# A change to a kernel

A Trainium2 kernel in raw Bass. Each change is traced through the code before it is run; then its result is given, and at the end why.

## The inputs

From the reference program:

~~~python
D_MODEL = 1024
BATCH = 1
SEQ = 1024
DEPTH = 1
DEC_BATCH = 8
DEC_SEQ = 16
PAST_LEN = 512
CHUNK = 64
N_HEADS = 8
HEAD_DIM = 64
ATTN_WIDTH = N_HEADS * HEAD_DIM
LRU_WIDTH = D_MODEL - ATTN_WIDTH
LRU_BLOCKS = 8
LRU_BLOCK_DIM = LRU_WIDTH // LRU_BLOCKS
CONV_W = 4
RGLRU_C = 8.0
D_FF = 4 * D_MODEL
Q_BLOCK = 128
EPS = 1e-6
ATTN_SCALE = 1.0 / math.sqrt(HEAD_DIM)
SPLITS = (ATTN_WIDTH, 2 * ATTN_WIDTH, 3 * ATTN_WIDTH, 3 * ATTN_WIDTH + N_HEADS,
          3 * ATTN_WIDTH + N_HEADS + LRU_WIDTH)
IN_WIDTH = 3 * ATTN_WIDTH + N_HEADS + 2 * LRU_WIDTH
kernel_name = "hymba_fox_rglru_streaming_step"
_drawn_inputs = setup_inputs
def setup_inputs(seed: int = 0) -> dict:
    key = jax.random.key(seed)
    ks = jax.random.split(key, 32)
    f32 = jnp.float32
    nrm = lambda k, shape, s: jax.random.normal(k, shape, f32) * s
    u = jax.random.uniform(ks[14], (DEPTH, LRU_WIDTH), f32, 0.9, 0.999)
    return {
        "x_prompt": nrm(ks[0], (BATCH, SEQ, D_MODEL), 1.0),
        "x_sample": nrm(ks[1], (DEC_BATCH, DEC_SEQ, D_MODEL), 1.0),
        "cache_k": nrm(ks[2], (DEPTH, DEC_BATCH, PAST_LEN, N_HEADS, HEAD_DIM), 1.0),
        "cache_v": nrm(ks[3], (DEPTH, DEC_BATCH, PAST_LEN, N_HEADS, HEAD_DIM), 1.0),
        "cache_logf": jax.nn.log_sigmoid(3.0 + nrm(ks[4], (DEPTH, DEC_BATCH, PAST_LEN, N_HEADS), 1.0)),
        "state_h": nrm(ks[5], (DEPTH, DEC_BATCH, LRU_WIDTH), 0.5),
        "state_conv": nrm(ks[6], (DEPTH, DEC_BATCH, CONV_W - 1, LRU_WIDTH), 1.0),
        "ln1": 1.0 + nrm(ks[7], (DEPTH, D_MODEL), 0.02),
        "w_in": nrm(ks[8], (DEPTH, D_MODEL, IN_WIDTH), D_MODEL ** -0.5),
        "b_f": 3.0 + nrm(ks[9], (DEPTH, N_HEADS), 0.5),
        "q_gain": 1.0 + nrm(ks[10], (DEPTH, HEAD_DIM), 0.02),
        "k_gain": 1.0 + nrm(ks[11], (DEPTH, HEAD_DIM), 0.02),
        "conv_w": nrm(ks[12], (DEPTH, CONV_W, LRU_WIDTH), CONV_W ** -0.5),
        "conv_b": nrm(ks[13], (DEPTH, LRU_WIDTH), 0.02),
        "w_gate_a": nrm(ks[15], (DEPTH, LRU_BLOCKS, LRU_BLOCK_DIM, LRU_BLOCK_DIM), LRU_BLOCK_DIM ** -0.5),
        "b_gate_a": nrm(ks[16], (DEPTH, LRU_WIDTH), 0.1),
        "w_gate_x": nrm(ks[17], (DEPTH, LRU_BLOCKS, LRU_BLOCK_DIM, LRU_BLOCK_DIM), LRU_BLOCK_DIM ** -0.5),
        "b_gate_x": nrm(ks[18], (DEPTH, LRU_WIDTH), 0.1),
        "lru_lambda": jnp.log(u) - jnp.log1p(-u),
        "g_attn_out": 1.0 + nrm(ks[19], (DEPTH, ATTN_WIDTH), 0.02),
        "g_lru_out": 1.0 + nrm(ks[20], (DEPTH, LRU_WIDTH), 0.02),
        "w_out": nrm(ks[21], (DEPTH, D_MODEL, D_MODEL), D_MODEL ** -0.5),
        "ln2": 1.0 + nrm(ks[22], (DEPTH, D_MODEL), 0.02),
        "w_up": nrm(ks[23], (DEPTH, D_MODEL, D_FF), D_MODEL ** -0.5),
        "w_down": nrm(ks[24], (DEPTH, D_FF, D_MODEL), D_FF ** -0.5),
    }
def setup_inputs(seed=0):
    import zlib
    import numpy as np
    out = dict(_drawn_inputs(seed))
    spreads = {}
    factors = {'q_gain': 5.587, 'k_gain': 2.759, 'g_attn_out': 5.538, 'g_lru_out': 5.747, 'ln2': 3.722}
    for name, (base, spread) in spreads.items():
        noise = np.random.default_rng([zlib.crc32(name.encode()), seed]).standard_normal(out[name].shape)
        drawn = base * np.exp(spread * noise) if base else spread * noise
        out[name] = __import__('jax').numpy.asarray(drawn.astype(out[name].dtype))
    for name, factor in factors.items():
        out[name] = (out[name] * factor).astype(out[name].dtype)
    return out
~~~

## The kernel

This version passes the check below. Parts that the changes do not touch are left out, as marked.

~~~python
from contextlib import ExitStack
import numpy as np
import concourse.bass as bass
from concourse import mybir
F32 = mybir.dt.float32
F32R = mybir.dt.float32r
BF16 = mybir.dt.bfloat16
ALU = mybir.AluOpType
ACT = mybir.ActivationFunctionType
AX_X = mybir.AxisListType.X
P = 128
D = 1024
SEQ = 1024
DEC_B = 8
DEC_T = 16
# ... lines 16 to 44 left out
SPAN = 4 * P
STEPS = 24
HI_PAIR = 13
def attention_step(s):
    return (s % 2, 0, s // 2) if s < 8 else (s % 2, 1, (s - 8) // 2)
def streaming_step(nc, x_prompt, x_sample, cache_k, cache_v, cache_logf, state_h, state_conv, ln1, w_in, b_f,
# ... lines 51 to 55 left out
    def sem(name):
        return ctx.enter_context(nc.semaphore(name))
# ... lines 58 to 70 left out
    pt = sb(over, "pt", [P, 6, SPAN])
# ... lines 72 to 92 left out
    cmask = sb(front, "cmask", [P, P], BF16)
    ident_b = sb(front, "ident_b", [P, P], BF16)
# ... lines 95 to 155 left out
    v_last = sb(last_values, "v_last", [P, 4, SPAN])
    last_values.close()
    tr = sb(lru, "tr", [P, T_ALL])
    decay = sb(lru, "decay", [P, T_ALL])
    ti = sb(lru, "ti", [P, T_ALL])
    xpad = sb(lru, "xpad", [P, 3 + SEQ])
    spad = sb(lru, "spad", [P, DEC_B, 3 + DEC_T])
    gate_w = sb(lru, "gate_w", [P, 2, P])
    ah = sb(lru, "ah", [P, DEC_B])
    xc = sb(lru, "xc", [P, T_ALL])
    gy = sb(lru, "gy", [P, T_ALL])
    lru.close()
    front.close()
    out = ExitStack()
    wa_last = sb(out, "wa_last", [P, 2, D], F32R)
    wr = sb(out, "wr", [P, LC, 2, D], F32R)
    x_e = sb(out, "x_e", [P, 2, KC, P])
    sq = sb(out, "sq", [P, KC, P])
    ssq = sb(out, "ssq", [P, 2, P])
    ln2_b = sb(out, "ln2_b", [P, KC, P])
    ms2 = sb(out, "ms2", [P, 2, 2])
    rs2 = sb(out, "rs2", [P, 2, 2])
    wa = sb(out, "wa", [P, LC - 1, 2, D], F32R)
    kept = raw[0:36, 3, 0:LW]
    out.close()
    mlp = ExitStack()
    wu_hi = sb(mlp, "wu_hi", [P, 2, KC, P], F32R)
    wu_lo = sb(mlp, "wu_lo", [P, 2, KC, P], F32R)
    u1_hi = sb(mlp, "u1_hi", [P, 7, GN], F32R)
    u1_lo = sb(mlp, "u1_lo", [P, 7, GN], F32R)
    u2_hi = sb(mlp, "u2_hi", [P, 7, P], F32R)
    u2_lo = sb(mlp, "u2_lo", [P, 7, P], F32R)
    u8_hi = sb(mlp, "u8_hi", [P, 2, P], F32R)
    u8_lo = sb(mlp, "u8_lo", [P, 2, P], F32R)
    up = sb(mlp, "up", [P, 4, GN])
    wd_hi = sb(mlp, "wd_hi", [P, 7, SPAN], F32R)
    wd_lo = sb(mlp, "wd_lo", [P, 7, SPAN], F32R)
    mlp.close()
    psum = ctx.enter_context(nc.psum_tensor("psum", [P, 8, 512], F32))
    c_dram = nc.dram_tensor("c_scratch", [H, 2, SEQ], F32).ap()
    den_dram = nc.dram_tensor("den_scratch", [PAIRS, 4, 2, SPAN], F32).ap()
    share_dram = nc.dram_tensor("share_scratch", [PAIRS, 4, SPAN], F32).ap()
    x_landed = [sem(f"x_landed{i}") for i in range(3)]
    small_in = sem("small_in")
    ln1_in = sem("ln1_in")
    wf_in = sem("wf_in")
    consts_built = sem("consts_built")
    consts_ready = sem("consts_ready")
    x_squared = sem("x_squared")
    x_mean = sem("x_mean")
    x_rstd = sem("x_rstd")
    x_normed = sem("x_normed")
    x_turned = sem("x_turned")
    h_hi_ready = sem("h_hi_ready")
    h_lo_ready = sem("h_lo_ready")
    rows_turned = sem("rows_turned")
    wf_split = sem("wf_split")
    f_done = sem("f_done")
    f_copied = sem("f_copied")
    f_turned = sem("f_turned")
    wf_ready = sem("wf_ready")
    params_copied = sem("params_copied")
    l_abs = sem("l_abs")
    l_exp = sem("l_exp")
    logf_ready = sem("logf_ready")
    c_turned = sem("c_turned")
    c_own_ready = sem("c_own_ready")
    c_scanned = sem("c_scanned")
    c_split = sem("c_split")
    c_saved = sem("c_saved")
    c_past_ready = sem("c_past_ready")
    operands_set = sem("operands_set")
    raw_in = [sem(f"raw_in{i}") for i in range(4)]
    w_hi, w_lo = sem("w_hi"), sem("w_lo")
    pair_proj, pair_sq, v_done = sem("pair_proj"), sem("pair_sq"), sem("v_done")
    s4_ready, rs4_ready, qk_ready, qk_turned = sem("s4_ready"), sem("rs4_ready"), sem("qk_ready"), sem("qk_turned")
    hi_done, lo_done = sem("hi_done"), sem("lo_done")
    dup_in = [sem("dup_in0"), sem("dup_in1")]
    c_rows_in, shift_zeroed = sem("c_rows_in"), sem("shift_zeroed")
    k_out = [sem(f"k_out{i}") for i in range(3)]
# ... lines 236 to 241 stand in the diff
    q_blocks_ready = sem("q_blocks_ready")
    kc_in = [sem(f"kc_in{i}") for i in range(2)]
    vc_in, vk_in = sem("vc_in"), sem("vk_in")
    kc_turned, kts_a, kts_b = sem("kc_turned"), sem("kts_a"), sem("kts_b")
    s_scores, s_top, s_exp = sem("s_scores"), sem("s_top"), sem("s_exp")
    s_turned, s_pta, s_ptb, s_pv, s_out = sem("s_turned"), sem("s_pta"), sem("s_ptb"), sem("s_pv"), sem("s_out")
    s_shared, s_back = sem("s_shared"), sem("s_back")
    proj_done, gate_done, gw_in, gates_free = sem("proj_done"), sem("gate_done"), sem("gw_in"), sem("gates_free")
    xr_copied, gate_read, decays_ready, xc_ready = sem("xr_copied"), sem("gate_read"), sem("decays_ready"), sem("xc_ready")
    one_minus_a2, root_ready, mix_ready = sem("one_minus_a2"), sem("root_ready"), sem("mix_ready")
    ln2_in = sem("ln2_in")
    xe_in = [sem("xe_in0"), sem("xe_in1")]
    mix_sq, mix_ssq, mix_sums, mix_ms, mix_rs = sem("mix_sq"), sem("mix_ssq"), sem("mix_sums"), sem("mix_ms"), sem("mix_rs")
    wo_rounded, wo_ready, lru_spent = sem("wo_rounded"), sem("wo_ready"), sem("lru_spent")
    xc_spent, wo_pooled = sem("xc_spent"), sem("wo_pooled")
    early_hi, early_lo = sem("early_hi"), sem("early_lo")
    mix_hi, mix_lo, out_done = sem("mix_hi"), sem("mix_lo"), sem("out_done")
    x1_ready, x1_sq, x1_ms, x1_rs = sem("x1_ready"), sem("x1_sq"), sem("x1_ms"), sem("x1_rs")
    h2_ready, h2_turned, h2_hi, h2_lo = sem("h2_ready"), sem("h2_turned"), sem("h2_hi"), sem("h2_lo")
    up_done, up_read, up_squared, u_ready = sem("up_done"), sem("up_read"), sem("up_squared"), sem("u_ready")
    down_done, y_added = sem("down_done"), sem("y_added")
    wu_rounded, wu_ready, wd_rounded, wd_ready = sem("wu_rounded"), sem("wu_ready"), sem("wd_rounded"), sem("wd_ready")
    u_rounded, u_combined, wd_combined = sem("u_rounded"), sem("u_combined"), sem("wd_combined")
    wu1_ready = sem("wu1_ready")
    late_ready, x1_parted, y_joined = sem("late_ready"), sem("x1_parted"), sem("y_joined")
    dve_step = sem("dve_step")
    act_step = sem("act_step")
    stored = sem("stored")
    kept_turned = sem("kept_turned")
    kept_copied = sem("kept_copied")
    SMALL = 1 + 6 + 1 + 1 + 1 + 1 + 2 + KP
    def flat(ap):
        return ap.rearrange("a b d -> (a b) d")
    xp_rows = flat(x_prompt)
    xs_rows = flat(x_sample)
    def x_rows(t):
        return xp_rows[t * P:(t + 1) * P, :] if t < SEQ // P else xs_rows[:, :]
    w_in_k = w_in[0].rearrange("(k p) n -> p k n", p=P)
    V_LRU = 4 * PAIRS
    RAW_LRU = 32 * PAIRS
    RAW_OUT = RAW_LRU + 16 * LC
    RAW_MLP = RAW_OUT + 16
    RAW_DOWN = RAW_LRU + 48
    U_A11, U_A12, U_A22, U_S2, U_S4, U_S3, U_S1 = range(7)
    W_B11, W_T1, W_B21, W_B22, W_T2, W_T3, W_T4 = range(7)
    PRODUCTS = 31
    PAIR_AT = (0, 7, 14, 24)
    TILE8_AT = 21
    PAIR_TILES = ((0, 3), (1, 4), (2, 5), (6, 7))
    PAIR_ADDS = (2, 2, 1, 1, 1, 2, 1)
    ADDS_OF = PAIR_ADDS * 3 + (2, 1, 1) + PAIR_ADDS
    ADDS = sum(ADDS_OF)
    def adds_of(n):
        return sum(ADDS_OF[:n])
    LAST_TILES = (0, 3, 1, 4, 2, 5, 6, 7, 8)
    def product_bank(n):
        return 3 + n % 5
    def up_bank(m):
        return m % 3
    def two_banks(b):
        return psum[:, b:b + 2, :].rearrange("p a n -> p (a n)")
    def head_rows(hp):
        return slice(hp * DH, (hp + 1) * DH)
    SHIFT_ROWS = (slice(96, 100), slice(32, 36))
    DECAY_ROWS = (slice(64, 66), slice(0, 2))
    def turned_banks(t):
        if t == NT - 1:
            return 0, 1, slice(0, P)
        return (2, 3, slice(t * P, (t + 1) * P)) if t < 4 else (0, 1, slice((t - 4) * P, (t - 3) * P))
    def past_bank(b):
        return (4 if b < 4 else 2) + b % 2
    S_SCORES = 0
    def last_piece(p):
        return 4 if p < PAIRS - 1 else 5
    def weights_bank(g):
        return 6 if g == 0 else 0
    def sample_out_bank(g):
        return 7 if g == 0 else 0
    def lru_banks(c):
        return ((4, 5, 3), (2, 6, 1), (0, 7)) if c == 0 else ((0, 1, 2), (3, 4, 5), (6, 7))
    EARLY = 3
    def out_banks(t, half):
        if t == 0:
            return ((0, 6), (1, 7))[half]
        if t == 1:
            return ((2, 0), (3, 1))[half]
        return ((4, 0), (2, 1))[half]
    SUMS, KEPT, H2 = 5, 3, 6
    def out_block(j):
        if j < LC - 1:
            return wa[:, j]
        return wa_last if j < LC else wr[:, j - LC]
    def wo_hi(j):
        return out_block(j)[:, 0, :]
    def wo_lo(j):
        return out_block(j)[:, 1, :]
    def wo_raw(j):
        if j < LC:
            return 2 + j % 2, RAW_LRU + 16 * (j // 2) + 16
        return j - LC, RAW_OUT + 16 if j < LC + 2 else RAW_LRU + 48
    BOUND_ORDER = [("b", 0, 0), ("b", 0, 1), ("b", 0, 2), ("b", 0, 3), ("s", 0, 0),
                   ("b", 1, 0), ("b", 1, 1), ("b", 1, 2), ("b", 1, 3), ("b", 0, 4), ("s", 1, 0),
                   ("b", 1, 4), ("b", 0, 5), ("b", 1, 5), ("b", 0, 6), ("b", 1, 6), ("b", 0, 7), ("b", 1, 7),
                   ("s", 0, 1), ("s", 1, 1)]
    BOUND_AFTER = {(0, 2): ("b", 0, 0), (0, 3): ("b", 0, 1), (1, 0): ("b", 0, 3), (1, 1): ("s", 0, 0), (1, 2): ("b", 1, 0),
                   (1, 3): ("b", 1, 1), (1, 4): ("s", 1, 0), (0, 5): ("b", 0, 4), (1, 5): ("b", 1, 4), (0, 6): ("b", 1, 5),
                   (1, 6): ("b", 0, 6), (0, 7): ("b", 1, 6), (1, 7): ("b", 0, 7)}
    def bounds_before(hp, t):
        return BOUND_ORDER.index(("b", hp, t))
    def shift_after(hp, qc):
        return BOUND_ORDER.index(("s", hp, qc)) + 1
    def bounds_issued(hp, t):
        return sum(kind == "b" for kind, _, _ in BOUND_ORDER[:bounds_before(hp, t) + 1])
    def bound_bank(hp, t):
        if t < 4:
            return 6 + (5 * hp + t) % 2
# ... lines 358 to 363 stand in the diff
    class Steps:
        def __init__(self, eng, s):
            self.eng, self.s, self.n, self.base = eng, s, 0, 0
        def did(self, ins):
            ins.then_inc(self.s, 1)
            self.n += 1
        def link(self, ins):
            self.did(ins)
            self.eng.wait_ge(self.s, self.base + self.n)
        def enter(self, i, per, before):
            self.base, self.n = before + i * per, 0
        def leave(self, per, before, times):
            assert self.n == per, (self.n, per)
            self.base, self.n = 0, before + per * times
    with nc.allow_non_contiguous_dma(reason="narrow columns of small arrays"), nc.Block() as block:
        @block.sync
        def _(sp):
            n_stored = 0
            def store(dst, src):
                nonlocal n_stored
                sp.dma_start(dst, src).then_inc(stored, 16)
                n_stored += 1
            sp.dma_start(x_in[:, 0, :], x_rows(0)).then_inc(x_landed[0], 16)
            sp.dma_start(ln1_b[:], ln1.to_broadcast([P, D])).then_inc(ln1_in, 16)
            sp.dma_start(x_in[:, 1, :], x_rows(1)).then_inc(x_landed[1], 16)
            sp.dma_start(x_in[:, 2, :], x_rows(2)).then_inc(x_landed[2], 16)
            sp.dma_start(rows[R_CONVW:R_CONVW + CW, :], conv_w[0]).then_inc(small_in, 16)
            for r, a in ((R_CONVB, conv_b), (R_BGA, b_gate_a), (R_BGX, b_gate_x), (R_LAM, lru_lambda),
                         (R_GAO, g_attn_out), (R_GLO, g_lru_out)):
                sp.dma_start(rows[r:r + 1, :], a).then_inc(small_in, 16)
            sp.dma_start(rows[R_H0:R_H0 + DEC_B, :], state_h[0]).then_inc(small_in, 16)
            sp.dma_start(rows[R_CONV:ROWS, :], state_conv[0].rearrange("b j c -> (b j) c")).then_inc(small_in, 16)
            sp.dma_start(bf_b[:], b_f.to_broadcast([P, H])).then_inc(small_in, 16)
            sp.dma_start(kgain[:], k_gain.to_broadcast([P, DH])).then_inc(small_in, 16)
            for hp in range(2):
                sp.dma_start(qgain[hp * DH:(hp + 1) * DH, :], q_gain.rearrange("a d -> d a")).then_inc(small_in, 16)
            sp.dma_start(wf_raw[:], w_in_k[:, :, F_COL:F_COL + H]).then_inc(wf_in, 16)
            for kt in range(KP):
                sp.dma_start(cl[:, kt, :].rearrange("p (b h) -> p b h", b=DEC_B),
                             cache_logf[0, :, kt * P:(kt + 1) * P, :].rearrange("b p h -> p b h")).then_inc(small_in, 16)
            def pair_weights(p, j):
                for kk in range(2):
                    sp.dma_start(raw[:, j, kk * PW3:(kk + 1) * PW3].rearrange("p (a n) -> p a n", a=3),
                                 w_in[0, (2 * j + kk) * P:(2 * j + kk + 1) * P, 0:3 * AW].rearrange(
                                     "p (a n) -> p a n", a=3)[:, :, p * P:(p + 1) * P]).then_inc(raw_in[j], 16)
            for t in range(3, NT):
                sp.wait_ge(x_turned, 2 * (t - 3) + 2)
                sp.dma_start(x_in[:, t % 3, :], x_rows(t)).then_inc(x_landed[t % 3], 16)
            for j in range(4):
                pair_weights(0, j)
            def past_keys(p, b):
                sp.dma_start(k_c[:, b % 2, :, :], cache_k[0, b, :, 2 * p:2 * p + 2, :].rearrange(
                    "(t p) h d -> p t (h d)", p=P)).then_inc(kc_in[b % 2], 16)
            def past_values(p, g):
                for b in range(4):
                    src = cache_v[0, 4 * g + b, :, 2 * p:2 * p + 2, :].rearrange("(t p) h d -> p t (h d)", p=P)
                    if g == 0:
                        sp.dma_start(v_c[:, b, :, :], src).then_inc(vc_in, 16)
                    else:
                        sp.dma_start(kts[:, b, :].rearrange("p (t n) -> p t n", t=KP), src).then_inc(vk_in, 16)
            def lru_weights(c, u):
                at = (XR_COL, YG_COL)[u] + c * P
                sp.dma_start(raw[:, u, :].rearrange("p (k n) -> p k n", k=KC),
                             w_in_k[:, :, at:at + P]).then_inc(raw_in[u], 16)
            def gates(c):
                for g, w in enumerate((w_gate_a, w_gate_x)):
                    for b in range(2):
                        sp.dma_start(gate_w[b * DH:(b + 1) * DH, g, b * DH:(b + 1) * DH],
                                     w[0, 2 * c + b]).then_inc(gw_in, 16)
            sp.wait_ge(logf_ready, 1)
            for t in range(NT - 1):
                store(logf_prompt[0, 0, t * P:(t + 1) * P, :], l_f[:, t * H:(t + 1) * H])
            store(logf_sample[0].rearrange("b t h -> (b t) h"), l_f[:, (NT - 1) * H:NT * H])
            def keys_out(p, t):
                sp.wait_ge(qk_ready, NT * p + t + 1)
                rows_of = k_prompt[0, 0, t * P:(t + 1) * P] if t < NT - 1 else k_sample[0].rearrange("b t h d -> (b t) h d")
                sp.dma_start(rows_of[:, 2 * p:2 * p + 2, :],
                             qk[:, t % 3, P:2 * P].rearrange("p (h d) -> p h d", h=2)).then_inc(k_out[t % 3], 16)
            def decay_rows(p):
                for hp in range(2):
# ... lines 444 to 580 left out
            for t in range(2, 5):
                load_next(t)
            sp.wait_ge(kept_copied, 1)
            store(h_prompt[0, :, :], kept[0:1, :])
            store(h_sample[0, :, :], kept[1:9, :])
            store(conv_prompt[0, 0, :, :], kept[9:12, :])
            store(conv_sample[0].rearrange("b j c -> (b j) c"), kept[12:36, :])
            for t in range(5, NT):
                load_next(t)
            sp.wait_ge(stored, 16 * n_stored)
            down_weights(0)
            with sp.Fori(0, NFB - 1) as i:
                sp.wait_ge(wu_ready, i + 1)
                up_weights(i + 1, 0)
                sp.wait_ge(wu1_ready, i + 1)
                up_weights(i + 1, 1)
                sp.wait_ge(wd_ready, 7 * i + 7)
                down_weights(i + 1)
            def y_out(t):
                rows_of = y_prompt[0, t * P:(t + 1) * P, :] if t < NT - 1 else y_sample.rearrange("b t d -> (b t) d")
                store(rows_of.rearrange("p (k n) -> p k n", k=KC), mix[:, :, t * P:(t + 1) * P])
            for i, t in enumerate(LAST_TILES):
                sp.wait_ge(y_added, 1 + ADDS * (NFB - 1) + 2 * i + 2)
                y_out(t)
            sp.wait_ge(stored, 16 * n_stored)
        @block.gpsimd
        def _(pool):
            n = Steps(pool, consts_built)
            n.link(nc.gpsimd.memset(ident[:], 0.0))
            n.link(nc.gpsimd.affine_select(ident[:], ident[:], [[-1, P]], ALU.not_equal, 1.0, base=0, channel_multiplier=1))
            n.link(nc.gpsimd.memset(neg_half[:], -0.5))
            nc.gpsimd.memset(ones_col[:], 1.0).then_inc(consts_ready, 1)
            for t in range(NT):
                pool.wait_ge(x_mean, t + 1)
                nc.gpsimd.tensor_tensor(x_rs[:, t:t + 1], x_ms[:, t:t + 1], neg_half[:, 0:1], ALU.pow).then_inc(x_rstd, 1)
            n.link(nc.gpsimd.memset(ones_w[:], 1.0))
            n.link(nc.gpsimd.memset(c_past[:], 0.0))
            n.link(nc.gpsimd.memset(build2[:], 0.0))
            n.link(nc.gpsimd.affine_select(build2[:], build2[:], [[-1, P]], ALU.is_ge, MASKED, base=0, channel_multiplier=1))
            n.link(nc.gpsimd.tensor_copy(cmask[:], build2[:]))
            n.link(nc.gpsimd.tensor_copy(ident_b[:], ident[:]))
            n.link(nc.gpsimd.memset(block_of[:], 1.0))
            n.link(nc.gpsimd.affine_select(block_of[:], block_of[:], [[-DEC_T, DEC_B]], ALU.is_ge, 0.0, base=0,
                                           channel_multiplier=1))
            n.link(nc.gpsimd.affine_select(block_of[:], block_of[:], [[DEC_T, DEC_B]], ALU.is_ge, 0.0,
                                           base=DEC_T - 1, channel_multiplier=-1))
            n.link(nc.gpsimd.memset(neg_eye[:], 0.0))
            n.link(nc.gpsimd.affine_select(neg_eye[:], neg_eye[:], [[-1, 4]], ALU.not_equal, -1.0, base=0,
                                           channel_multiplier=1))
            n.link(nc.gpsimd.memset(ones_s[:], 1.0))
            n.link(nc.gpsimd.memset(dens[:, 0, 0:P], 0.0))
            for hp in range(2):
                n.link(nc.gpsimd.memset(QA[head_rows(1 - hp), hp, :].bitcast(F32), 0.0))
                n.link(nc.gpsimd.memset(KA[head_rows(1 - hp), hp, :].bitcast(F32), 0.0))
                n.link(nc.gpsimd.memset(QA[DECAY_ROWS[hp], hp, :].bitcast(F32), 1.0))
                nc.gpsimd.memset(KA[SHIFT_ROWS[hp], hp, :].bitcast(F32), 1.0).then_inc(operands_set, 1)
            pool.wait_ge(operands_set, 2)
            er = build[:, :].rearrange("p (a g h q) -> p a g h q", a=PAIRS, g=DEC_B, h=2)
            n.link(nc.gpsimd.memset(build[:], 0.0))
            for r in range(2):
                n.link(nc.gpsimd.affine_select(er, er, [[-2, PAIRS], [-8, DEC_B], [-1, 2], [0, DEC_T]], ALU.not_equal,
                                               1.0, base=-64 * r, channel_multiplier=1))
            n.link(nc.gpsimd.tensor_copy(e_row[:].rearrange("p a m -> p (a m)"), build[:]))
            for g in range(2):
                for hp, fill in enumerate((-(2.0 ** 50), 2.0 ** 50)):
                    v = build[:, hp * P:(hp + 1) * P].rearrange("p (b t) -> p b t", b=DEC_B)
                    n.link(nc.gpsimd.memset(build[:, hp * P:(hp + 1) * P], 0.0))
                    n.link(nc.gpsimd.affine_select(v, v, [[-32, DEC_B], [-1, DEC_T]], ALU.is_ge, fill,
                                                   base=P * g - DEC_T * hp, channel_multiplier=1))
                    n.link(nc.gpsimd.affine_select(v, v, [[32, DEC_B], [0, DEC_T]], ALU.is_ge, fill,
                                                   base=DEC_T * (hp + 1) - 1 - P * g, channel_multiplier=-1))
                n.link(nc.gpsimd.tensor_tensor(build[:, 0:P], build[:, 0:P], build[:, P:2 * P], ALU.mult))
                nc.gpsimd.tensor_copy(smask[:, g, :], build[:, 0:P]).then_inc(consts_ready, 1)
                pool.wait_ge(consts_ready, 2 + g)
            for p in range(PAIRS):
                if p >= 1:
                    pool.wait_ge(st_done, STEPS * p)
                    for hp in range(2):
                        nc.gpsimd.memset(QA[SHIFT_ROWS[hp], hp, :].bitcast(F32), 0.0).then_inc(shift_zeroed, 1)
                        pool.wait_ge(shift_zeroed, 2 * p - 1 + hp)
# ... lines 661 to 666 stand in the diff
            pool.wait_ge(proj_done, 6 * LC)
            pool.wait_ge(mix_shared, PAIRS)
            nc.gpsimd.tensor_copy(h_hi[:, 0:LC, 0:EARLY * P], mix[:, 0:LC, 0:EARLY * P]).then_inc(early_hi, 1)
            pool.wait_ge(early_hi, 1)
            for j in (LC, LC + 1):
                pool.wait_ge(raw_in[wo_raw(j)[0]], wo_raw(j)[1])
                nc.gpsimd.tensor_scalar(wo_hi(j), raw[:, wo_raw(j)[0], :], param[:, j - LC, R_GLO:R_GLO + 1], None,
                                        ALU.mult).then_inc(wo_pooled, 1)
                pool.wait_ge(wo_pooled, j - LC + 1)
            def mix_rstd(t):
                pool.wait_ge(mix_ms, t + 1)
                nc.gpsimd.tensor_tensor(rs2[:, t % 2, :], ms2[:, t % 2, :], neg_half[:, 0:2], ALU.pow).then_inc(mix_rs, 1)
            mix_rstd(0)
            for t in range(NT):
                if t < NT - 1:
                    mix_rstd(t + 1)
                pool.wait_ge(x1_ms, t + 1)
                nc.gpsimd.tensor_tensor(x_rs[:, t:t + 1], x_ms[:, t:t + 1], neg_half[:, 0:1], ALU.pow).then_inc(x1_rs, 1)
            def combined(ins, s, value):
                ins.then_inc(s, 1)
                pool.wait_ge(s, value)
            def t1(b):
                for k in range(2):
                    pool.wait_ge(raw_in[2 + k], RAW_DOWN + 16 * b + 16)
                combined(nc.gpsimd.tensor_tensor(raw[:, 2, SPAN:], raw[:, 2, SPAN:], raw[:, 2, 0:SPAN], ALU.subtract),
                         wd_combined, 4 * b + 1)
            def combine_early(b):
                a11, a12, a21, a22 = up[:, 0, :], up[:, 1, :], up[:, 2, :], up[:, 3, :]
                b11, b21, first, b22 = raw[:, 2, 0:SPAN], raw[:, 3, 0:SPAN], raw[:, 2, SPAN:], raw[:, 3, SPAN:]
                pool.wait_ge(u_ready, 4 * b + 2)
                combined(nc.gpsimd.tensor_tensor(a22, a21, a22, ALU.add), u_combined, 8 * b + 1)
                pool.wait_ge(wd_ready, 7 * b + 4)
                combined(nc.gpsimd.tensor_tensor(b22, b22, first, ALU.subtract), wd_combined, 4 * b + 2)
                combined(nc.gpsimd.tensor_tensor(a21, a11, a21, ALU.subtract), u_combined, 8 * b + 2)
                combined(nc.gpsimd.tensor_tensor(a11, a22, a11, ALU.subtract), u_combined, 8 * b + 3)
                combined(nc.gpsimd.tensor_tensor(a12, a12, a11, ALU.subtract), u_combined, 8 * b + 4)
                combined(nc.gpsimd.tensor_tensor(b11, b22, b11, ALU.subtract), wd_combined, 4 * b + 3)
                combined(nc.gpsimd.tensor_tensor(b21, b21, b22, ALU.subtract), wd_combined, 4 * b + 4)
            def late_lo(b, n, lo, hi, src):
                pool.wait_ge(u_rounded, 9 * b + n)
                combined(nc.gpsimd.tensor_tensor(lo, src, hi.bitcast(F32), ALU.subtract), late_ready, 5 * b + n - 4)
            def combine_late(b):
                a11, a12, a21, a22 = up[:, 0, 0:P], up[:, 1, 0:P], up[:, 0, P:2 * P], up[:, 1, P:2 * P]
                late_lo(b, 5, u2_lo[:, U_A11:U_A12 + 1, :], u2_hi[:, U_A11:U_A12 + 1, :], up[:, 0:2, 0:P])
                late_lo(b, 6, u2_lo[:, U_A22, :], u2_hi[:, U_A22, :], a22)
                combined(nc.gpsimd.tensor_tensor(a22, a21, a22, ALU.add), u_combined, 8 * b + 5)
                combined(nc.gpsimd.tensor_tensor(a21, a11, a21, ALU.subtract), u_combined, 8 * b + 6)
                combined(nc.gpsimd.tensor_tensor(a11, a22, a11, ALU.subtract), u_combined, 8 * b + 7)
                combined(nc.gpsimd.tensor_tensor(a12, a12, a11, ALU.subtract), u_combined, 8 * b + 8)
                late_lo(b, 7, u8_lo[:], u8_hi[:], up[:, 0:2, 2 * P:GN])
                late_lo(b, 8, u2_lo[:, U_S3:U_S1 + 1, :], u2_hi[:, U_S3:U_S1 + 1, :], up[:, 0:2, P:2 * P])
                late_lo(b, 9, u2_lo[:, U_S2:U_S4 + 1, :], u2_hi[:, U_S2:U_S4 + 1, :], up[:, 0:2, 0:P])
            def up_lo(b):
                pool.wait_ge(wu_rounded, 2 * b + 2)
                combined(nc.gpsimd.tensor_tensor(wu_lo[:, 1, :, :].rearrange("p k n -> p (k n)"), raw[:, 1, :],
                                                 wu_hi[:, 1, :, :].rearrange("p k n -> p (k n)").bitcast(F32),
                                                 ALU.subtract), wu1_ready, b + 1)
            t1(0)
            combine_early(0)
            with pool.Fori(0, NFB - 2) as b:
                up_lo(b + 1)
                combine_late(b)
                t1(b + 1)
                combine_early(b + 1)
            up_lo(NFB - 1)
            combine_late(NFB - 2)
            last = NFB - 1
            for i, (lo, hi, src) in enumerate((
                    (u2_lo[:, U_A11:U_A12 + 1, :], u2_hi[:, U_A11:U_A12 + 1, :], up[:, 0:2, 0:P]),
                    (u2_lo[:, U_S3:U_S1 + 1, :], u2_hi[:, U_S3:U_S1 + 1, :], up[:, 0:2, P:2 * P]),
                    (u8_lo[:], u8_hi[:], up[:, 0:2, 2 * P:GN]))):
                pool.wait_ge(u_rounded, 9 * last + 3 + i)
                nc.gpsimd.tensor_tensor(lo, src, hi.bitcast(F32), ALU.subtract).then_inc(late_ready, 1)
        @block.scalar
        def _(act):
            a = Steps(act, act_step)
            def turn_hi(t):
                for b in range(2):
                    act.wait_ge(x_turned, 2 * t + b + 1)
                    nc.scalar.copy(h_hi[:, 4 * b:4 * b + 4, t * P:(t + 1) * P],
# ... lines 747 to 807 left out
            def pair_act(p):
# ... lines 809 to 840 left out
                def exp(s):
                    act.wait_ge(st_done, STEPS * p + s + 1)
                    if s >= 6:
                        act.wait_ge(den_done, 6 * p + (s - 6) // 4 + 1)
                    a0, a1 = step_queries(s)
                    nc.scalar.activation(pt[:, s % 6, 0:a1 - a0], psum[:, 2 + s % 2, 0:a1 - a0],
                                         ACT.Exp).then_inc(exp_done, 1)
# ... lines 848 to 853 left out
                for s in range(STEPS):
# ... lines 855 to 1593 left out
        def _(pe):
# ... lines 1595 to 1633 left out
            def turn_forgets():
# ... lines 1635 to 1639 left out
                for kt in range(KP):
                    nc.tensor.transpose(psum[0:64, 0, kt * P:(kt + 1) * P], cl[:, kt, :], ident[:])
# ... lines 1642 to 1644 left out
            def turn_past(p, b):
# ... lines 1646 to 1649 left out
                elif b == 4:
                    pe.wait_ge(exp_done, STEPS * (p + 1))
                elif b not in (1, 5):
                    pe.wait_ge((kts_a, kts_b)[b % 2], 4 * p + b // 2)
                for kt in range(KP):
                    last = nc.tensor.transpose(psum[:, past_bank(b), kt * P:(kt + 1) * P], k_c[:, b % 2, kt, :], ident[:])
                last.then_inc(kc_turned, 1)
            def score_streams(p, g):
# ... lines 1658 to 1668 left out
                nc.tensor.matmul(new, ident_b[:], smask[:, g, :], start=False, stop=False)
# ... lines 1670 to 1678 left out
            def turn_stream_probs(p, g):
# ... lines 1680 to 1684 left out
                for kt in range(KP):
                    nc.tensor.transpose(psum[:, bank, kt * P:(kt + 1) * P], probs[:, g, kt * P:(kt + 1) * P], ident[:])
                nc.tensor.transpose(psum[:, bank + 1, 0:P], probs[:, g, PAST:KEYS], ident[:]).then_inc(s_turned, 1)
            def stream_values(p, g):
# ... lines 1689 to 1693 left out
                for kt in range(KP):
                    for b in range(4):
                        past = kts if p < PAIRS - 1 else v_last
                        values = v_c[:, b, kt, :] if g == 0 else past[:, b, kt * P:(kt + 1) * P]
                        last = nc.tensor.matmul(psum[b * 32:(b + 1) * 32, bank, 0:P],
                                                pts[:, kt * P + b * 32:kt * P + (b + 1) * 32], values,
                                                start=False, stop=kt == KP - 1)
# ... lines 1701 to 1708 left out
                if i == 1:
                    score_streams(p, 1)
                    turn_stream_probs(p, 0)
                if i == 2:
                    stream_values(p, 0)
                    turn_stream_probs(p, 1)
                if i == 3:
                    turn_back(p, 0)
                    stream_values(p, 1)
                if i == last_piece(p):
                    turn_back(p, 1)
            def pair_pe(p):
                def project(t, amid):
                    if t >= 2:
                        pe.wait_ge(qk_ready, NT * p + t - 1)
                        pe.wait_ge(v_done, NT * p + t - 1)
                    for part in range(4):
                        last = split_product(
                            psum[:, 4 + t % 2, 0:PW3],
                            lambda k: h_hi[:, 2 * part + k, tile(t)], lambda k: h_lo[:, 2 * part + k, tile(t)],
                            lambda k: wp_hi[:, 2 * part + k, :], lambda k: wp_lo[:, 2 * part + k, :], 2, part == 0, part == 3)
                        if part < 3:
                            amid(t, part)
                    last.then_inc(pair_proj, 1)
                def turn_qk(t):
                    pe.wait_ge(qk_ready, NT * p + t + 1)
                    if t == 4 and p >= 1:
                        pe.wait_ge(s_out, 2 * p)
                    if t == 6:
                        pe.wait_ge(hi_done, HI_PAIR * p + 8)
                    if t == NT - 1:
                        pe.wait_ge(hi_done, HI_PAIR * p + 12)
                        pe.wait_ge(lo_done, NT * p + 8)
                    qb, kb, _ = turned_banks(t)
                    at = slice((t % 4) * P, (t % 4 + 1) * P)
                    nc.tensor.transpose(psum[:, qb, at], qk[:, t % 3, 0:P], ident[:])
                    nc.tensor.transpose(psum[:, kb, at], qk[:, t % 3, P:2 * P], ident[:]).then_inc(qk_turned, 1)
                def bound(hp, t):
                    if hp == 0 and t == 0:
                        pe.wait_ge(c_rows_in, 32 * p + 32)
                        if p >= 1:
                            pe.wait_ge(shift_zeroed, 2 * p)
                    if t % 2 == 0:
                        pe.wait_ge(hi_done, HI_PAIR * p + (0, 0, 4, 8)[t // 2] + 2 * hp + 2)
                    if (hp, t) in BOUND_AFTER:
                        pe.wait_ge(bound_read, 20 * p + BOUND_ORDER.index(BOUND_AFTER[hp, t]) + 1)
                    if (hp, t) == (0, 4):
                        pe.wait_ge(lo_done, NT * p + 4)
                    for part in range(t // 4 + 1):
                        keys = slice(part * SPAN, min((t + 1) * P, (part + 1) * SPAN))
                        bank = bound_bank(hp, t) + part
                        n = keys.stop - keys.start
                        at_end = part == t // 4
                        last = nc.tensor.matmul(psum[:, bank, 0:n], QA[:, hp, tile(t)], KA[:, hp, keys],
                                                start=True, stop=not at_end)
                        if at_end:
                            last = nc.tensor.matmul(psum[:, bank, n - P:n], ident_b[:], cmask[:], start=False, stop=True)
                    last.then_inc(bound_done, 1)
                def turn_tops(hp, qc):
                    pe.wait_ge(bound_read, 20 * p + ((4, 9)[hp] if qc == 0 else 18))
                    nc.tensor.transpose(psum[0:4, turned_tops_bank(hp, qc), 0:P], tops[:, hp, 4 * qc:4 * qc + 4],
                                        ident[:]).then_inc(tops_turned, 1)
                def scores(s):
                    hp, qc, kt = attention_step(s)
                    a0, a1 = step_queries(s)
                    n = a1 - a0
                    if s >= 2:
                        pe.wait_ge(exp_done, STEPS * p + s - 1)
                    if s == 0:
                        pe.wait_ge(lo_done, NT * p + 4)
                        pe.wait_ge(dup_in[0], 64 * p + 64)
                    if s == 8:
                        pe.wait_ge(lo_done, NT * p + 6)
                        pe.wait_ge(dup_in[1], 64 * p + 64)
                    if s == 0:
                        pe.wait_ge(bound_read, 20 * p + BOUND_ORDER.index(("b", 0, 5)) + 1)
                    if s == 16:
                        pe.wait_ge(lo_done, NT * p + 8)
                    if qc == 1 and kt == 0:
# ... lines 1788 to 1795 stand in the diff
                def values(kt_of):
                    s = 2 * kt_of
                    _, qc, kt = attention_step(s)
                    a0, a1 = step_queries(s)
                    if s == 0:
# ... lines 1801 to 1806 stand in the diff
                                                pt[:, (s + hp) % 6, 0:a1 - a0], start=kt == 0, stop=kt == 4 * qc + 3)
                    last.then_inc(pv_done, 1)
                def weight_sums(kt_of):
                    for i in range(4):
                        s = 2 * kt_of + i
                        _, qc, kt = attention_step(s)
                        a0, a1 = step_queries(s)
                        last = nc.tensor.matmul(psum[32 * i:32 * i + 32, 5 if qc == 0 else 7, a0 - qc * SPAN:SPAN], ones_s[:],
                                                pt[:, s % 6, 0:a1 - a0], start=kt < 2, stop=kt >= 4 * qc + 2)
                    last.then_inc(den_done, 1)
                pe.wait_ge(w_lo, 4 * p + 4)
                def amid(t, quarter):
                    if (t, quarter) == (6, 1):
                        bound(0, 2)
                        bound(0, 3)
                    if (t, quarter) == (7, 1):
                        bound(1, 1)
                        bound(1, 2)
                    if (t, quarter) == (7, 2):
                        bound(1, 3)
                        bound(0, 4)
                    if (t, quarter) == (8, 1):
                        bound(1, 4)
                        bound(0, 5)
                    if (t, quarter) == (8, 2):
                        turn_qk(7)
                for t in range(NT):
                    project(t, amid)
                    if p >= 1:
                        samples_meanwhile(p - 1, t)
                    if 1 <= t < 8:
                        turn_qk(t - 1)
                    if p == 0 and t == 2:
                        turn_forgets()
                    if t == 5:
                        bound(0, 0)
                        bound(0, 1)
                    if t == 6:
                        turn_tops(0, 0)
                        bound(1, 0)
                    if t == 7:
                        turn_tops(1, 0)
                scores(0)
                scores(1)
                bound(1, 5)
                meanwhile = {0: (0, 6), 1: (1, 6), 2: (0, 7)}
                for u in range(STEPS // 2):
                    if u == 3:
                        bound(1, 7)
                    if u < STEPS // 2 - 1 and u != 3:
                        scores(2 * u + 2)
                        scores(2 * u + 3)
                    values(u)
                    if u % 2 == 1:
                        weight_sums(u - 1)
                    if u in meanwhile:
                        bound(*meanwhile[u])
                    if u == 5:
                        turn_qk(NT - 1)
                    if u == 3:
                        turn_tops(0, 1)
                        turn_tops(1, 1)
                        scores(8)
                        scores(9)
                    if u in (8, 9, 10):
                        turn_past(p, u - 8)
                turn_past(p, 3)
                score_streams(p, 0)
                turn_past(p, 4)
                turn_past(p, 5)
            for p in range(PAIRS):
                pair_pe(p)
            def chunk(c):
                banks = lru_banks(c)
                for u in range(2):
                    pe.wait_ge(w_lo, V_LRU + 2 * c + u + 1)
                    for g in range(G):
                        n = slice(g * GN, (g + 1) * GN)
                        if c == 0 and u == 1 and g == 1:
                            pe.wait_ge(s_pta, 2 * PAIRS)
# ... lines 1887 to 2119 left out
~~~

## The check

Each version is built for the chip and then run in the instruction-level simulator with its race detector on. The run must end, and the outputs must be finite and agree with the reference within bounds. A version can fail by a data race, a semaphore race, a deadlock, NaN or inf, wrong values, a read of memory that it has not written, or a refusal by the build. The simulator fills memory that was never written with NaN and refuses most reads of bytes that still belong to an earlier tile. The race detector takes semaphore waits and drains, with what follows from them, as order. Queue order serves between TensorE's matmuls and transposes, except in the row-tile case below; on another engine it does not order a compute instruction's write after an earlier compute instruction's read, whatever the distance. It also counts as data races, when nothing orders them, two engines on one PSUM bank and 32-partition quadrant, reads included; two matmuls from different row tiles of one tiling mode into one bank and quadrant; and two Pool instructions in which different Q7 cores both read or both write the same 16 partitions, the cores being counted from each operand's start partition. A wait on an engine's compute instruction covers its earlier compute instructions. Most reads of SBUF or PSUM bytes last written under another tensor's name are refused, padding included.

## Change 1, to the kernel above

~~~diff
--- before.py
+++ after.py
@@ -236,6 +236,7 @@
     v_out = sem("v_out")
     bound_done, bound_read, tops_turned = sem("bound_done"), sem("bound_read"), sem("tops_turned")
     st_done, exp_done, pv_done, den_done = sem("st_done"), sem("exp_done"), sem("pv_done"), sem("den_done")
+    pt_masked = sem("pt_masked")
     o_copied, den_copied = sem("o_copied"), sem("den_copied")
     den_saved, den_cols_in, shares_saved, shares_in = sem("den_saved"), sem("den_cols_in"), sem("shares_saved"), sem("shares_in")
     den_inverted, mix_shared = sem("den_inverted"), sem("mix_shared")
@@ -358,6 +359,7 @@
         return 2 if (hp, t) in ((0, 4), (0, 5)) else 6
     def turned_tops_bank(hp, qc):
         return 6 + hp
+    MASKED_STEPS = [s for s in range(STEPS) if attention_step(s)[1] == attention_step(s)[2] // 4]
     def step_queries(s):
         _, qc, kt = attention_step(s)
         return max(kt * P, qc * SPAN), (qc + 1) * SPAN
@@ -661,6 +663,10 @@
                 for t in range(NT):
                     pool.wait_ge(s4_ready, NT * p + t + 1)
                     nc.gpsimd.tensor_tensor(rs4[:, t % 2, :], m4[:, t % 2, :], neg_half[:], ALU.pow).then_inc(rs4_ready, 1)
+                for s in MASKED_STEPS:
+                    pool.wait_ge(exp_done, STEPS * p + s + 1)
+                    nc.gpsimd.affine_select(pt[:, s % 6, 0:P], pt[:, s % 6, 0:P], [[1, P]], ALU.is_ge, 0.0, base=0,
+                                            channel_multiplier=-1).then_inc(pt_masked, 1)
             pool.wait_ge(st_done, STEPS * PAIRS)
             n.link(nc.gpsimd.memset(gate_w[:], 0.0))
             nc.gpsimd.memset(xpad[:, 0:3], 0.0).then_inc(gates_free, 1)
@@ -1788,8 +1794,6 @@
                         pe.wait_ge(bound_read, 20 * p + shift_after(hp, qc))
                     out = psum[:, 2 + s % 2, 0:n]
                     nc.tensor.matmul(out, KA[:, hp, tile(kt)], QA[:, hp, a0:a1], start=True, stop=False)
-                    if a0 == kt * P:
-                        nc.tensor.matmul(psum[:, 2 + s % 2, 0:P], cmask[:], ident_b[:], start=False, stop=False)
                     nc.tensor.matmul(out, cross_qk[:, kt // 4, 1, hp, tile(kt % 4)],
                                      cross_qk[:, qc, 0, hp, a0 - qc * SPAN:a1 - qc * SPAN],
                                      start=False, stop=True).then_inc(st_done, 1)
@@ -1801,6 +1805,8 @@
                         pe.wait_ge(qk_ready, NT * p + NT)
                         pe.wait_ge(v_done, NT * p + NT)
                     pe.wait_ge(exp_done, STEPS * p + s + 2)
+                    if s in MASKED_STEPS:
+                        pe.wait_ge(pt_masked, len(MASKED_STEPS) * p + MASKED_STEPS.index(s) + 2)
                     for hp in range(2):
                         r = head_rows(hp)
                         last = nc.tensor.matmul(psum[r, 4 if qc == 0 else 6, a0 - qc * SPAN:SPAN], v1[:, kt, r],
~~~

### Trace

1. The hunks in order.
- New semaphore `pt_masked`.
- New list `MASKED_STEPS` from `attention_step`.
- Pool, per pair p: wait on `exp_done`, in-place `affine_select` on `pt[:, s % 6, 0:P]`, increment of `pt_masked`.
- PE `scores`: the `cmask` matmul into banks 2/3 is removed.
- PE `values`: new wait on `pt_masked`.

2. `MASKED_STEPS` by hand, condition `qc == kt // 4`. For s = 0..7, qc = 0 and kt = 0..3: all included. For s = 8..15, qc = 1 and kt = 0..3: excluded. For s = 16..23, kt = 4..7: included. That is 16 steps, the same set as the removed `a0 == kt * P`. `pt_masked` reaches 64 over four pairs (8 heads, two per pair).

3. The select. In `scores` the stationary operand is `KA`, so partitions are keys and columns are queries from `a0`. Pattern `[[1, P]]` with `channel_multiplier=-1` gives query − key ≥ 0 kept, otherwise 0.0. The removed mask was `cmask` transposed: `build2` keeps partition − column ≥ 0, and the transpose gives query ≥ key. The directions agree. `pt` comes from `sb(...)`, so it is SBUF and legal for GpSimd. `exp(s)` writes `pt[:, s % 6, 0:a1 - a0]`, at least 128 columns (s = 6: 384..512), and the Pool waits `exp_done >= STEPS * p + s + 1` before reading.

4. Is the wait in `values` counted right? s = 0, p = 0: index 0 + 2 = 2, selects 0 and 1. s = 6: 8. s = 16: index 8 + 2 = 10, selects 16 and 17. s = 22, p = 3: 48 + 14 + 2 = 64, the final count. The Pool alone increments. The Trainium skill, "GPSIMD Engine Reference", says each core works in order on its own 16 partitions and an instruction completes only when all eight are done, so count k means the first k selects.

5. The other reader, `weight_sums(u - 1)`, has no wait of its own. At u = 1 it reads s = 0..3 after `values(1)` waited for 4. At u = 9 it reads 16..19 after the wait for 12; at u = 11, 20..23 after 16. The wait stands earlier in the PE stream, so the denominators see masked data.

6. Slot reuse. `exp(s)` for s ≥ 6 waits `den_done >= 6p + (s - 6)//4 + 1`. s = 6 overwrites slot 0 after the sums of 0..3, which follow select 0. s = 22 overwrites slot 4 (step 16) and waits 6p + 5, the sums of 16..19. Selects 16 and 17 land in slots written after the sums of steps 10 and 11. Across pairs, `exp(0)` waits on `st_done` of a later PE matmul, which covers the last sums. Two selects on one slot, such as 0 and 6, are chained through the same waits.

7. Can the Pool and PE wait on each other? All nine `rs4` operations precede the selects. `values(0)` already waits `qk_ready >= NT * p + NT`, which needs them, and select 0 needs only `exp(0)`. The next pair's `pool.wait_ge(st_done, STEPS * p)` follows select 23, which needs `scores(23)`, issued at u = 10 before `values(11)`. No cycle appears in the printed lines.

8. The removed matmul carried no wait or increment and had `start=False, stop=False`; the group still opens and closes on the two remaining matmuls. What it did carry was the order mask-then-exp. Now `nc.scalar.activation(pt..., ACT.Exp)` sees the unmasked upper triangle.

9. Does that exponent stay in range? `bound` still adds `cmask`, so the per-query shift is the maximum over allowed keys only. The gains are scaled by 5.587 and 2.759. With normalised q and k the score q·k/8 has a standard deviation near 15.4 and a ceiling of 8 × 15.4 = 123. fp32 exp overflows above 88.7. Query 0 sees only key 0, so its shift is one draw of deviation 15.4, against 127 future keys. The difference has deviation 21.8. The decay term has the positive sign for future keys: about 0.055 per step with `b_f` near 3 and more once the projection's spread is included, so up to about 7 to 11 at key 127.

10. Counting the events. For query 0 the threshold is about 82, or 3.75 deviations: 9e-5 × 127 keys × 8 heads ≈ 0.1. Query 1 (maximum of two, mean +8.7) adds a few thousandths; later queries add less. Query 0's shift is its own token's q·k, still roughly one draw. A head with low `b_f` raises the count. Overflow is thus a minority event, perhaps 15 to 25 percent. If it occurs, the inf sits where query < key, exactly the entries the select replaces with 0.0 rather than multiplies, before any matmul reads them. It would count only as inf on the way.

11. Weighing. No race, miscount or cycle was found. The riskiest new access is the in-place Pool write to `pt`, closed by `pool.wait_ge(exp_done, ...)` before it and `pe.wait_ge(pt_masked, ...)` after it. The one possible fault is a transient inf from the unmasked exp, which depends on the drawn data. The declaration helper `sb` and the rest of `pair_act` are left out. The forecast is a pass, with inf on the way as the main risk.

Verdict before the run: it passes the check (chance of passing: 62 in 100).

### Result

The version failed with a data race.

~~~text
RaceCondition: Serialization hazard (Pool instruction with Q7 core 6 writing SBUF partitions 96-111 then Pool instruction with Q7 core 0 writing SBUF partitions 96-111): the earlier instruction is Pool instruction #84 and engine Pool is only synchronized with Pool instructions through #80 when the current instruction issues; two Q7 cores both reading, or both writing, the same 16 SBUF partitions at the same time can corrupt data and hang the Pool engine (seen on trn2 hardware). Make the Pool engine wait for the earlier instruction's completion before it issues the current one.
Earlier instruction:
I-746 :  PL TensorScalarAffineSelect wait:S[exp_done]>=24 out=[dt.float32@pt_set+2560:[[3072, 128], [1, 128]]] in=[R[Pool_zero], dt.float32@pt_set+2560:[[3072, 128], [1, 128]]] base=0 pattern=[[1, 128]] channel_multiplier=-1 compare_op=AluOpType.is_ge fill_value=nan  update:S[pt_masked]++1
Current instruction:
I-748 :  PL Memset wait:S[st_done]>=24 out=[dt.float32@QA_set+196608:[[2048, 4], [1, 1024]]] mode=Const constant=0  update:S[shift_zeroed]++1
~~~

## Trying a fix

The earlier instruction, Pool #84, waits for `exp_done` 24: it is the select of step 23 in pair 0. Its operand starts at partition 0, so core 6 writes partitions 96-111. The current memset clears `QA[SHIFT_ROWS[0], 0, :]`, which starts at partition 96, so core 0 writes there. The memset waits only for `st_done` 24. PE issues `scores(23)` at u = 10, before `values(10)`; its latest mask wait was in `values(9)`, for 12, which ends at select 19. That is #80; the selects of steps 20 to 23 stay uncovered. The added `affine_select` set this off. The memset needs a wait for all 16 selects of each earlier pair. The other printed Pool operations after selects start at partition 0, so one wait beside `st_done` serves.

~~~diff
--- before.py
+++ after.py
@@ -658,4 +658,5 @@
                 if p >= 1:
                     pool.wait_ge(st_done, STEPS * p)
+                    pool.wait_ge(pt_masked, len(MASKED_STEPS) * p)
                     for hp in range(2):
                         nc.gpsimd.memset(QA[SHIFT_ROWS[hp], hp, :].bitcast(F32), 0.0).then_inc(shift_zeroed, 1)
~~~

Before pair p's memsets the Pool now waits for `pt_masked` 16, 32 or 48, the exact count of selects already issued, so every select has completed and no cycle is added. The second memset, at partition 32, is covered too, and `shift_zeroed` already orders the memsets before later Pool work. The remaining risk is an unmasked exponent that overflows in some pair, or a second race in a left-out line; a pass is more likely. Chance of passing: 77 in 100.

The patched version passed the check.

The run confirms the order: the Pool instruction hazard no longer appears, though the patched version was not run on a chip. The patch cures the fault and keeps the masking; it gives up the overlap of one pair's last selects with the next pair's memsets. One false clause: "The other printed Pool operations after selects start at partition 0"; the `hp` = 1 memset starts at 32. A wait after the `MASKED_STEPS` loop would also serve.

## Why change 1 failed

The rule comes from the check and its message: cores count from each operand's start partition, so different tensors do not keep two Q7 cores off the same 16 partitions. In the original kernel the `rs4` operations preceded the memset, likely covered through `qk_ready >= NT * p + NT` in `values(0)`. The message reports corruption and hangs on trn2.

The trace in hindsight. Step 7 reached the place: "The next pair's `pool.wait_ge(st_done, STEPS * p)` follows select 23". It tested only for a cycle and never asked what the Pool issues after that wait, nor which selects `st_done` = 24 proves complete. The printed PE order, `SHIFT_ROWS` and the check's text on start partitions were enough to answer both.

Step 4 took the fixed mapping, "each core works in order on its own 16 partitions", without comparing it with that text. That mapping holds only for operands that start at partition 0. The selects do, so the count of step 4 stands; the memsets at partitions 96 and 32 do not, and for them the mapping is false. Step 11's "No race" is false: its closing waits order `pt` against ScalarE and PE, but not a pair's last selects against the next pair's memsets. Its "The one possible fault is a transient inf" is false for the same reason.

The semaphore counts of steps 2 and 4 to 6 recount correctly. The other suspected fault, an inf from the unmasked `Exp` (steps 9 and 10), rests on lines the patched version keeps, and it did not fail the check on these inputs.

To carry over. When Pool instructions are added, list the Pool instructions before and after them, across the loop edge too, and compare start partitions. Where the start partitions put different cores on the same 16 partitions, and both instructions read them or both write them, check that the waits before the later one prove the earlier one complete, not just some earlier count.
